# A change to a kernel

A Trainium2 kernel in raw Bass. Each change is traced through the code before it is run; then its result is given, and at the end why.

## The inputs

From the reference program:

~~~python
D_MODEL = 1024
BATCH = 1
SEQ = 1024
DEPTH = 1
N_META = 16
HG_HEADS = 8
HG_DK = 128
HG_DV = D_MODEL // HG_HEADS
HG_KWIDTH = HG_HEADS * HG_DK
HG_VWIDTH = HG_HEADS * HG_DV
CHUNK = 64
SUB = 16
POOL_WINDOWS = (2, 4, 8, 16)
POOL_GROUPS = len(POOL_WINDOWS)
POOL_WIDTH = D_MODEL
POOL_GDIM = POOL_WIDTH // POOL_GROUPS
EPS = 1e-6
IN_SIZES = (HG_KWIDTH, HG_KWIDTH, HG_VWIDTH, HG_VWIDTH, POOL_WIDTH, POOL_WIDTH, D_MODEL, D_MODEL)
IN_COLS = sum(IN_SIZES)
kernel_name = 'hybrid_hgrn2_pool_block'
_drawn_inputs = setup_inputs
def setup_inputs(seed: int = 0) -> dict:
    key = jax.random.key(seed)
    ks = jax.random.split(key, 13)
    nrm = jax.random.normal
    d = D_MODEL
    f32 = jnp.float32
    return {
        'x': nrm(ks[0], (BATCH, SEQ, d), f32),
        'meta_tokens': nrm(ks[1], (N_META, d), f32),
        'norm_w': 1.0 + 0.02 * nrm(ks[2], (DEPTH, d), f32),
        'w_in': nrm(ks[3], (DEPTH, d, IN_COLS), f32) * d ** -0.5,
        'b_in': 0.01 * nrm(ks[4], (DEPTH, IN_COLS), f32),
        'lb_logits': 0.1 * nrm(ks[5], (DEPTH + 1, HG_KWIDTH), f32),
        'hg_norm_w': 1.0 + 0.02 * nrm(ks[6], (DEPTH, HG_VWIDTH), f32),
        'pool_w': nrm(ks[7], (DEPTH, POOL_GROUPS, POOL_GDIM, POOL_GDIM), f32) * POOL_GDIM ** -0.5,
        'pool_scale': 1.0 + 0.02 * nrm(ks[8], (DEPTH, POOL_WIDTH), f32),
        'w_down_hg': nrm(ks[9], (DEPTH, HG_VWIDTH, d), f32) * HG_VWIDTH ** -0.5,
        'w_down_pool': nrm(ks[10], (DEPTH, POOL_WIDTH, d), f32) * POOL_WIDTH ** -0.5,
        'w_out': nrm(ks[11], (DEPTH, d, d), f32) * d ** -0.5,
        'final_norm_w': 1.0 + 0.02 * nrm(ks[12], (d,), f32),
    }
def setup_inputs(seed=0):
    import zlib
    import numpy as np
    out = dict(_drawn_inputs(seed))
    spreads = {}
    factors = {'meta_tokens': 4.583,
     'norm_w': 3.662,
     'b_in': 6.119,
     'hg_norm_w': 8.0,
     'pool_scale': 8.0,
     'final_norm_w': 2.89}
    for name, (base, spread) in spreads.items():
        noise = np.random.default_rng([zlib.crc32(name.encode()), seed]).standard_normal(out[name].shape)
        drawn = base * np.exp(spread * noise) if base else spread * noise
        out[name] = jnp.asarray(drawn.astype(out[name].dtype))
    for name, factor in factors.items():
        out[name] = (out[name] * factor).astype(out[name].dtype)
    return out
~~~

## The kernel

This version passes the check below. Parts that the changes do not touch are left out, as marked.

~~~python
from contextlib import ExitStack
import concourse.bass as bass
from concourse import mybir
ALU = mybir.AluOpType
ACT = mybir.ActivationFunctionType
AX = mybir.AxisListType
F32 = mybir.dt.float32
F32R = mybir.dt.float32r
U8 = mybir.dt.uint8
P = 128
D = 1024
NK = D // P
SEQ = 1024
META = 16
L = META + SEQ
HEADS = 8
CHUNKS = SEQ // P
LEVELS = 7
STEPS = 6
HALF = 512
KH = NK // 2
# ... lines 22 to 29 left out
EARLY = 2
EARLY_SUMS = [(p, s) for p in range(EARLY) for s in (S1, S2, S4)]
RING = 4
RAWS = 3
# ... lines 34 to 48 left out
P_POOL, P_MM, P_MH, P_DH, P_DP = 18, 26, 28, 32, 36
LAST = N_PAIRS - 1
ORDER = [(0, 0), (0, 1), (1, 0), (1, 1)] + [(p, i) for i in (5, 3, 2, 4, 6) for p in range(EARLY)]
ORDER += [(p, i) for p in range(2, N_PAIRS) for i in range(PRODUCTS)]
POS = {key: n for n, key in enumerate(ORDER)}
# ... lines 54 to 57 left out
COPY_ORDER = [(p, c) for c in (1, 5, 2) for p in range(EARLY)]
COPY_ORDER += [(p, c) for p in range(2, N_PAIRS) for c in (1, 2, 5)]
COPIED = {key: n + 1 for n, key in enumerate(COPY_ORDER)}
META_PAIRS = [p for p in range(N_PAIRS) if PAIRS[p][0] in ("FV", "U")]
META_AT = {p: n for n, p in enumerate(META_PAIRS)}
META_IN = {p: 1 if p >= 18 else 0 for p in META_PAIRS}
# ... lines 64 to 73 left out
GROUP = 32
GROUPS = P // GROUP
# ... lines 76 to 100 left out
def hybrid_block(nc, x, meta, norm_w, wstream, pool_w, b_in, lb_logits, hg_norm_w, pool_scale, final_norm_w, out):
    names = ExitStack()
    with names:
        sem_names = [
            "params_loaded", "logits_loaded", "norm_row_loaded", "x_loaded0", "x_loaded1", "x_loaded2", "x_loaded3",
            "x_loaded4", "early_loaded", "third_begun0", "third_begun1", "third_made0", "third_made1", "fifth_made",
            "raw_loaded0", "raw_loaded1", "raw_loaded2", "lb_shifted", "lb_exp", "consts_made", "masks_made",
# ... lines 108 to 114 stand in the diff
            "gates_done", "gs_made", "gate_done", "spill_made", "spill_stored0", "spill_stored1", "spill_stored2",
            "spill_stored3", "window_made", "p_hi", "pooled_done", "pgs_made", "pgate_done", "pw_loaded", "pw_hi", "pw_lo", "mix_mm", "c_made",
            "c_stored0", "c_stored1", "c_stored2", "c_stored3",
# ... lines 118 to 124 left out
        S = {n: names.enter_context(nc.semaphore(n)) for n in sem_names}
        tokens = x
        here = [16512]
        def at(name, shape, dtype, offset=None):
            size = 4 if dtype != U8 else 1
            for n in shape[1:]:
                size *= n
            if offset is None:
                offset = here[0]
                here[0] += (size + 31) // 32 * 32
            assert offset + size <= 229368, (name, offset + size)
            return nc.alloc_sbuf_tensor_at(name, shape, dtype, offset=offset)
# ... lines 137 to 148 left out
        r_hi = [at(f"r_hi{n}", [P, KH, HALF], F32R, R_AT + n * 16384) for n in range(7)]
        r_lo = [at(f"r_lo{n}", [P, KH, HALF], F32R, R_AT + n * 16384 + 8192) for n in range(7)]
        v6_whole = b11_whole = at("b11_whole", [P, KH, HALF], F32, R_AT + R_V4 * 16384)
        r_lo_f = [at(f"r_lo_f{n}", [P, KH, HALF], F32, R_AT + n * 16384 + 8192) for n in range(7)]
        here[0] = R_AT + 7 * 16384
        ring_at = here[0]
# ... lines 155 to 161 stand in the diff
        first = at("first", [P, HALF], F32)
        second = at("second", [P, HALF], F32)
        fifth = at("fifth", [P, HALF], F32)
        work = here[0]
        hm = at("hm", [P, 2, KH, GROUP], F32)
# ... lines 167 to 171 left out
        mask = at("mask", [P, MASKS, GROUP], U8)
        qx = at("qx", [P, 2, SEQ], F32)
        qt, qr = qx[:, 0, :], qx[:, 1, :]
        scratch = here[0]
        kt = at("kt", [P, L], F32)
        tree = at("tree", [P, L], F32)
# ... lines 178 to 185 stand in the diff
        qq = at("qq", [P, CHUNKS, 3 * 64], F32, st_at)
        ek_at = here[0]
        ek = at("ek", [P, SEQ], F32)
        mask1 = at("mask1", [P, MASKS, 64], F32, ek_at)
        att_near = at("att_near", [P, CHUNKS, GROUP], F32, work + 51712)
        mt = at("mt", [P, 2 * P], F32, work + 52736)
        stack = at("stack", [P, META], F32, work + 53760)
        assert here[0] <= work + 51712
        xsq = at("xsq", [P, D], F32, scratch - 8192)
        xin = [at(f"xin{n}", [P, D], F32, (scratch, scratch + 4096, scratch + 8192, fg_at, scratch - 4096)[n])
               for n in range(5)]
        raw_early = at("raw_early", [P, D], F32, vt_at)
        b12_whole = at("b12_whole", [P, KH, HALF], F32, R_AT + R_V7 * 16384)
        sums_early = [at(f"sum_early{n}", [P, HALF], F32, scratch + 4160 + 2048 * n) for n in range(4)]
        nw = at("nw", [P, D], F32, scratch + 12288)
        hrow = at("hrow", [P, 2, D], F32, scratch + 16384)
# ... lines 202 to 223 left out
        b11, b12, b21, b22, v5 = (at(f"stage{n}", [P, KH, HALF], F32, work + 8192 * n) for n in range(5))
# ... lines 225 to 241 left out
        row = at("row", [P, 2, D], F32, work)
        z1 = at("z1", [P, 2, HALF], F32, work + 8192)
        fnw = at("fnw", [P, D], F32, work + 12288)
# ... lines 245 to 250 left out
        acc = [names.enter_context(nc.psum_tensor(f"acc{n}", [P, HALF], F32)) for n in range(4)]
        levels = names.enter_context(nc.psum_tensor("levels", [P, 2, HALF], F32))
        lev, small = levels[:, 0, :], levels[:, 1, :]
        miscs = names.enter_context(nc.psum_tensor("miscs", [P, 2, HALF], F32))
        misc = (miscs[:, 0, :], miscs[:, 1, :])
        VM, KM, KVM = slice(128, 256), slice(256, 384), slice(384, 512)
        h_banks = ((misc[0], misc[1]), (lev, small))
        mix_banks = (lev, small, misc[0], misc[1])
# ... lines 259 to 266 left out
        raw_loaded = (S["raw_loaded0"], S["raw_loaded1"], S["raw_loaded2"])
# ... lines 268 to 277 left out
        def tile_of(i):
            return (META, 0) if i == 0 else (P, (i - 1) % 4 * P)
        def out_bank(v):
            return acc[(LAST + 1) % 2 if v % 4 == 0 else LAST % 2 if v % 4 == 3 else v % 4 + 1]
# ... lines 282 to 287 left out
        def sums_before(p):
            return len(EARLY_SUMS) + 4 * (p - EARLY)
        def sum_made(p, s):
            return EARLY_SUMS.index((p, s)) + 1 if p < EARLY else sums_before(p) + SUM_MADE[s]
        def bank_of(p, i):
            if p == 1 and i in (3, 5):
                return lev
            return acc[p % 2] if i in (0, 2, 4, 6) else acc[2] if i == 1 else acc[3]
        def quarter(p, n, t):
            kind = PAIRS[p][0]
            s, sm = slice(t * HALF, (t + 1) * HALF), slice(META + t * HALF, META + (t + 1) * HALF)
# ... lines 299 to 314 left out
            return m[2 * (p - P_DP) + n][:, s]
        def meta_part(p, n):
            return (fg, vt)[n][:, 0:META] if PAIRS[p][0] == "FV" else uu[:, n, 0:META]
# ... lines 318 to 323 stand in the diff
        def raw_half(p, n, half):
            return raw[(2 * p + n) % RAWS][:, half * HALF:(half + 1) * HALF]
        def operand(o):
# ... lines 327 to 329 left out
            return raw_half(p, 1, 1) if i == 6 else raw_half(p, 0, i)
        def raw_count(p, n):
            return 16 * ((2 * p + n) // RAWS + 1)
        def level_view(t, m, h):
            return t.rearrange("p (b h j) -> p b h j", h=2, j=1 << m)[:, :, h, :]
        def tree_at(m):
            if m == 0:
                return fg[:, :], META
# ... lines 338 to 340 left out
            return tree[:, lo:lo + n], (META >> m) if with_meta else 0
# ... lines 342 to 344 left out
        def pooled_at(g, k):
            return pool_buffers(g, k)[(WINDOWS[g].bit_length() - 1) % 2][:, META:L]
# ... lines 347 to 362 left out
        def _(sp):
            def load_raw(b):
                if b >= RAWS:
                    p, n = divmod(b - RAWS, 2)
                    if p < N_PAIRS:
                        sp.wait_ge(S["sums_made"], sums_before(max(p + 1, EARLY)))
                        sp.wait_ge(S["w_lo"], POS[p, 6 if n else 1] + 1)
                        if p in META_AT:
                            sp.wait_ge(S["meta_mm"], META_AT[p] + 1)
                    else:
                        sp.wait_ge(S["wo_lo"], b - RAWS - 2 * N_PAIRS + 1)
                sp.dma_start(raw[b % RAWS][:, :], wstream[b]).then_inc(raw_loaded[b % RAWS], 16)
# ... lines 375 to 378 left out
            sp.dma_start(xin[0][0:META, :], meta[:, :]).then_inc(x_loaded[0], 16)
# ... lines 380 to 426 left out
            for n, t in enumerate(T_ORDER):
                sp.wait_ge(S["row_right_done"], n + 1)
                sp.dma_start(out[t * P:(t + 1) * P, HALF:D], row[:, n % 2, HALF:D]).then_inc(right_stored[n % 2], 16)
# ... lines 430 to 433 left out
        def _(pool):
# ... lines 435 to 439 left out
            for n in range(GROUPS):
                steps.mark(pool.affine_select(out=stack[:, :], in_=stack[:, :], compare_op=ALU.not_equal, fill=1.0,
                                              base=-n * GROUP, pattern=[[-1, META]], channel_multiplier=1))
# ... lines 443 to 449 left out
            def x_rstd(i):
                rows = META if i == 0 else P
# ... lines 452 to 465 left out
            def spread_masks():
# ... lines 467 to 469 left out
                for g in range(GROUPS):
                    rows = slice(g * GROUP, (g + 1) * GROUP)
                    pool.tensor_copy(mask[rows, 0, :], whole[rows, rows])
                    ins = pool.tensor_copy(mask[rows, 2:MASKS, 0:16], mask1[rows, 2:MASKS, g * 16:(g + 1) * 16])
                ins.then_inc(S["masks_spread"], 1)
# ... lines 475 to 501 left out
            x_rstd(6)
            x_rstd(7)
            x_rstd(8)
# ... lines 505 to 510 stand in the diff
            def store_a(r):
                for t in range(2):
                    pool.wait_ge(S["a_made"], 2 * r + t + 1)
# ... lines 514 to 563 left out
            for v in range(CHUNKS):
                residual(v)
                if v == 4:
                    pool.wait_ge(S["m_lo"], len(M_SPLITS))
                    pool.dma_start(fnw[:, :], final_norm_w[0:1, :].to_broadcast([P, D])).then_inc(S["fnw_loaded"], 16)
# ... lines 569 to 573 left out
        def _(act):
            steps = Steps(act, S["act_step"])
            act.dma_start(nw[:, :], norm_w[0:1, :].to_broadcast([P, D])).then_inc(S["norm_row_loaded"], 16)
            act.dma_start(logits[:, :, :], lb_logits[:, :, :]).then_inc(S["logits_loaded"], 16)
            def high(o):
                p, i = ORDER[o]
                if i in SUM_OF:
                    if p < EARLY and i == 4:
                        act.wait_ge(third_made[p], 16)
                    else:
                        act.wait_ge(S["sums_made"], sum_made(p, SUM_OF[i]))
                else:
                    n = 1 if i == 6 else 0
                    act.wait_ge(raw_loaded[(2 * p + n) % RAWS], raw_count(p, n))
                after(act, S["mm_done"], o - RING + 1)
                act.activation(w_hi[o % RING][:, :], operand(o), ACT.Copy).then_inc(S["w_hi"], 1)
# ... lines 590 to 597 left out
            def meta_tile():
                act.wait_ge(S["h_tr"], 1)
                lower, upper = banks_of(0, META)
                act.wait_ge(S["hm_cleared"], 1)
                act.activation(hm[:, 0, :, 0:META], lower, ACT.Copy)
                act.activation(hm[:, 1, :, 0:META], upper, ACT.Copy).then_inc(S["hm_copied"], 1)
            def first_tile(i):
                act.wait_ge(S["h_tr"], i + 1)
                lower, upper = banks_of(i, P)
                c = slice((i - 1) * P, i * P)
                act.activation(r_hi[R_B11][:, :, c], lower, ACT.Copy).then_inc(S["h_hi"], 1)
                act.activation(r_hi[R_B21][:, :, c], upper, ACT.Copy)
                act.activation(r_lo_f[R_V4][:, :, c], upper, ACT.Copy).then_inc(S["h_copied"], 1)
            def second_tile(i):
                act.wait_ge(S["h_tr"], i + 1)
                lower, upper = banks_of(i, P)
                c = slice((i - 5) * P, (i - 4) * P)
                act.activation(r_hi[R_B22][:, :, c], upper, ACT.Copy).then_inc(S["h_hi"], 1)
                act.activation(b12_whole[:, :, c], lower, ACT.Copy)
                act.activation(r_lo_f[R_V7][:, :, c], upper, ACT.Copy).then_inc(S["h_copied"], 1)
            def v6_high(n):
                c = slice(n * 2 * P, (n + 1) * 2 * P)
                act.wait_ge(S["v6_made"], n + 1)
                act.activation(r_hi[R_V6][:, :, c], v6_whole[:, :, c], ACT.Copy).then_inc(S["v6_hi"], 1)
            def v5_high(n):
                c = slice(n * 2 * P, (n + 1) * 2 * P)
                act.wait_ge(S["v5_made"], 2 * n + 2)
                act.activation(r_hi[R_V5][:, :, c], r_lo_f[R_V6][:, :, c], ACT.Copy).then_inc(S["v5_hi"], 1)
            def v7_high(n):
                c = slice(n * 2 * P, (n + 1) * 2 * P)
                act.wait_ge(S["v7_made"], n + 1)
                act.activation(r_hi[R_V7][:, :, c], r_lo_f[R_V7][:, :, c], ACT.Copy).then_inc(S["v7_hi"], 1)
            def v4_high(n):
                c = slice(n * 2 * P, (n + 1) * 2 * P)
                act.wait_ge(S["v4_made"], n + 1)
                act.activation(r_hi[R_V4][:, :, c], r_lo_f[R_V4][:, :, c], ACT.Copy).then_inc(S["v4_hi"], 1)
            def copy_first(p):
                act.wait_ge(S["mm_done"], POS[p, 0] + 1)
# ... lines 636 to 638 left out
            def copy_second(p):
                act.wait_ge(S["mm_done"], POS[p, 2] + 1)
                if p == 1:
                    act.wait_ge(S["h_tr"], CHUNKS + 1)
                elif p:
                    act.wait_ge(S["added"], ADDED[p - 1, 12])
                leave(second_of(p)[:, :], bank_of(p, 2)[:, :], bias_of(p, 0)).then_inc(S["copied"], 1)
            def copy_early_fifth(p):
                act.wait_ge(S["mm_done"], POS[p, 5] + 1)
# ... lines 648 to 650 left out
            def copy_fifth(p):
                act.wait_ge(S["mm_done"], POS[p, 3] + 1)
# ... lines 653 to 658 left out
            def last_quarter(p):
                kind, g = PAIRS[p][0], (p - P_POOL) // 2
                act.wait_ge(S["mm_done"], POS[p, 6] + 1)
# ... lines 662 to 685 left out
                elif kind in ("QM", "MM", "MH"):
                    if p == 1:
                        act.wait_ge(S["h_tr"], CHUNKS + 1)
# ... lines 689 to 717 left out
            def extra(p, x):
                if (p, x) in SPILL_AT:
                    spill(p, x)
                elif PAIRS[p][0] == "PG":
                    pool_gate(p, x)
            def meta_copy(p):
                act.wait_ge(S["meta_mm"], META_AT[p] + 1)
                after(act, S["mt_turned"], META_AT[p])
                act.activation(mt[:, :], acc[3][:, 0:2 * P], ACT.Copy).then_inc(S["mt_copied"], 1)
            def meta_place(p, n):
                act.wait_ge(S["mt_turned"], META_AT[p] + 1)
                g = (p - P_POOL) // 2
                if PAIRS[p][0] == "FV":
                    if n:
                        after(act, S["v_tr"], p // 2)
                    elif p:
                        act.wait_ge(S["level_done"], (p // 2 - 1) * STEPS + 1)
                elif g:
                    act.wait_ge(S["window_made"], 2 * g)
                else:
                    uu_free(act)
                act.activation(meta_part(p, n), turned(p, n), ACT.Identity, bias=bias_of(p, n)) \
                    .then_inc(S["meta_placed"], 1)
            def during(p, i):
                if i == 0:
                    extra(p - 1, 2)
                    last_quarter(p - 1)
                elif i == 1:
                    copy_first(p)
                    if p in META_AT and META_IN[p] == 0:
                        meta_copy(p)
                elif i == 2 and p in META_AT and META_IN[p] == 1:
                    meta_copy(p)
                elif i == 3:
                    copy_second(p)
                    extra(p, 0)
                elif i == 4:
                    copy_fifth(p)
                elif i == 5 and p in META_AT:
                    meta_place(p, 0)
                elif i == 6:
                    extra(p, 1)
                    if p in META_AT:
                        meta_place(p, 1)
                if POS[p, i] + 3 < N_PROD:
                    high(POS[p, i] + 3)
            def prepare_even(r):
                act.wait_ge(S["added"], ADDED[qg(r), 12])
                after(act, S["kv_mm"], r)
                if r == 0:
                    act.wait_ge(S["masks_spread"], 1)
                even = level_view(ek[:, :], 0, 0)
                steps.mark(act.activation(even, level_view(qr, 0, 0), ACT.Copy))
            def prepare_odd(r):
                odd = level_view(ek[:, :], 0, 1)
                act.wait_ge(S["qt_made"], r + 1)
                act.activation(odd, level_view(qt, 0, 1), ACT.Copy)
                steps.settle()
                fours = qr.rearrange("p (b j) -> p b j", j=4)
                act.activation(fours[:, :, 2:3], fours[:, :, 1:2], ACT.Copy).then_inc(S["prepared"], 1)
            def gate_sigmoids(j):
                act.wait_ge(S["added"], ADDED[fv(j), 12])
                act.wait_ge(S["meta_placed"], 2 * META_AT[fv(j)] + 1)
# ... lines 781 to 783 left out
            def gates(j):
                one = slice(j, j + 1)
                steps.settle()
                act.activation(kt[:, :], kt[:, :], ACT.Copy, scale=one_minus_lb[:, one])
                act.activation(fg[:, :], fg[:, :], ACT.Identity, scale=one_minus_lb[:, one], bias=lb[:, one]) \
# ... lines 789 to 797 stand in the diff
                by_chunk = att[:, :].rearrange("p (c t) -> p c t", c=CHUNKS)
                for g in range(GROUPS):
                    rows = slice(g * GROUP, (g + 1) * GROUP)
                    ins = act.activation(by_chunk[rows, :, rows], att_near[rows, :, :], ACT.Copy)
                ins.then_inc(S["near_spread"], 1)
            def copy_k(r):
# ... lines 804 to 810 stand in the diff
                    ins = act.activation(vv[:, q * HALF:(q + 1) * HALF], misc[q][:, :], ACT.Square)
                ins.then_inc(S["o_squared"], 1)
            def gate_sigmoid(r, p):
# ... lines 814 to 828 left out
            high(0)
            first_tile(4)
            high(1)
# ... lines 832 to 834 left out
            high(2)
# ... lines 836 to 839 left out
            high(3)
            second_tile(7)
            second_tile(8)
            meta_copy(0)
            high(4)
            copy_first(1)
            high(5)
            v5_high(0)
            high(6)
# ... lines 849 to 851 left out
            high(7)
# ... lines 853 to 855 left out
            high(8)
            high(9)
            v7_high(0)
            v7_high(1)
            high(10)
            copy_second(0)
            meta_place(0, 0)
            high(11)
            copy_second(1)
            v4_high(0)
            v4_high(1)
            high(12)
            high(13)
            last_quarter(0)
            high(14)
            high(15)
            act.wait_ge(S["lb_made"], 1)
# ... lines 873 to 886 stand in the diff
                    prepare_even(r)
# ... lines 888 to 899 stand in the diff
                for i in range(5):
                    during(q, i)
                    if i == 3:
# ... lines 903 to 907 left out
                during(q, 5)
                gate_sigmoid(r, q)
                during(q, 6)
                square_o(r)
            def pooled_high(g, k):
                act.wait_ge(S["window_made"], 2 * g + k + 1)
                after(act, S["mix_mm"], 4 * g)
                act.activation(p_hi[:, k, :], pooled_at(g, k), ACT.Copy).then_inc(S["p_hi"], 1)
            def pool_weights_high(g):
                act.wait_ge(S["pw_loaded"], 16 * g + 16)
                after(act, S["mix_mm"], 4 * g)
                act.activation(pw_hi[:, :], pw[:, :], ACT.Copy).then_inc(S["pw_hi"], 1)
# ... lines 920 to 924 left out
            for p in range(P_POOL, P_MH):
                for i in range(PRODUCTS):
                    during(p, i)
                    g = (p - P_POOL) // 2
# ... lines 929 to 940 left out
            def operand_high(f, i):
                act.wait_ge(S["mm_done"], POS[(P_DH, P_DP)[f] - 1, i] + 1)
# ... lines 943 to 946 left out
                act.activation(r_hi[i][:, :, :], STAGED[i][:, :, :], ACT.Copy).then_inc(S["r_hi"], 1)
            for p in range(P_MH, LAST):
                for i in range(PRODUCTS):
                    during(p, i)
# ... lines 951 to 959 left out
            def out_high(q):
                n, k = divmod(q, 4)
                b = 2 * N_PAIRS + q
                act.wait_ge(raw_loaded[b % RAWS], 16 * (b // RAWS + 1))
                act.wait_ge(S["mm_done"], POS[LAST, 0] + 1 if n == 0 else N_PROD)
                act.activation(wo_hi[n][:, 2 * k:2 * k + 2, :], raw[b % RAWS][:, :].rearrange("p (k n) -> p k n", k=2),
                               ACT.Copy).then_inc(S["wo_hi"], 1)
            def m_high(k, t):
                n = M_SPLIT_AT[k, t]
                act.wait_ge(S["m_made"], M_MADE[k, t])
                if k < 6:
                    act.wait_ge(S["mm_done"], POS[LAST, 2 + k // 2] + 1)
                s = slice(t * HALF, (t + 1) * HALF)
                act.activation(m_hi[k][:, s], m[k][:, s], ACT.Copy).then_inc(S["m_hi"], 1)
# ... lines 974 to 990 left out
            during(LAST, 6)
            m_high(6, 1)
            last_quarter(LAST)
# ... lines 994 to 1001 left out
            def root_z(n):
                act.wait_ge(S["z_squared"], CHUNKS + n + 1)
                act.wait_ge(S["z_left_mean"], n - ROOT_FROM + 1)
                act.activation(z_root[:, n:n + 1], z_ss[:, 1, T_ORDER[n]:T_ORDER[n] + 1], ACT.Sqrt, scale=1.0 / D,
                               bias=z_left[:, n:n + 1]).then_inc(S["z_root"], 1)
            for v in range(2 * CHUNKS):
# ... lines 1008 to 1014 left out
                if v >= CHUNKS:
# ... lines 1016 to 1019 left out
                    act.activation(row[:, n % 2, 0:HALF], zz[:, t, :], ACT.Copy, scale=z_rs[:, n:n + 1]) \
# ... lines 1021 to 1024 left out
        def _(pe):
# ... lines 1026 to 1033 left out
            def operands_ready(p, i):
                pe.wait_ge(S["w_lo"], POS[p, i] + 1)
                if p == 0 and i == 0:
                    pe.wait_ge(S["b11_lo"], 4)
# ... lines 1038 to 1046 left out
                    pe.wait_ge(S["r_lo"], 7 * ((p - P_DH) // 4) + i + 1)
            def meta_turn(p):
                pe.wait_ge(S["mt_copied"], META_AT[p] + 1)
# ... lines 1050 to 1068 stand in the diff
                if part == 0:
                    if i == 0:
                        after(pe, S["c21_done"], p - 1)
                        if p > 1 and p - 1 in META_AT:
                            pe.wait_ge(S["meta_placed"], 2 * META_AT[p - 1] + 2)
                    elif i == 1:
                        bank_b_free(p)
                    elif i == 2:
                        pe.wait_ge(S["copied"], COPIED[p, 1])
                        if p in META_AT and p and META_IN[p] == 0:
                            meta_turn(p)
                    elif i == 3 and p < EARLY:
                        pe.wait_ge(S["copied"], COPIED[p, 5])
                    elif i == 3:
                        pe.wait_ge(S["added"], ADDED[p - 1, 12])
                        if p in META_AT:
                            pe.wait_ge(S["mt_copied"], META_AT[p] + 1)
                            if META_IN[p] == 1:
                                meta_turn(p)
                    elif i == 5 and p < EARLY:
                        pe.wait_ge(S["mt_copied"], 1)
                    elif i == 4:
                        pe.wait_ge(S["copied"], COPIED[p, 2])
                    elif i == 5:
# ... lines 1093 to 1096 left out
                elif p in META_AT and p and i == META_IN[p]:
# ... lines 1098 to 1100 left out
                elif (p, i) == (1, 5):
                    meta_turn(0)
                for k in (2 * part, 2 * part + 1):
                    w = slice(k * P, (k + 1) * P)
                    ins = three(bank[:, :], (w_hi[slot][:, w], w_lo[slot][:, w]), (r_hi[i][:, k, :], r_lo[i][:, k, :]),
                                i in (0, 1, 5 if p < EARLY else 3) and k == 0, k == KH - 1, True)
# ... lines 1107 to 1111 left out
            def h_transposes(i):
                rows = META if i == 0 else P
                pe.wait_ge(S["h_row"], i + 1)
                if i == 2:
                    pe.wait_ge(S["hm_copied"], 1)
# ... lines 1117 to 1123 left out
                ins.then_inc(S["h_tr"], 1)
            def v_transposes(r):
# ... lines 1126 to 1128 left out
                pe.wait_ge(S["meta_placed"], 2 * META_AT[p] + 2)
                after(pe, S["a_made"], 2 * r)
                for c in range(CHUNKS):
                    pe.transpose(misc[c // 4][:, (c % 4) * P:(c % 4 + 1) * P],
                                 vt[:, META + c * P:META + (c + 1) * P], ident[:, :])
                pe.transpose(small[0:META, VM], vt[:, 0:META], ident[:, :]).then_inc(S["v_tr"], 1)
            def step(r, i):
# ... lines 1136 to 1140 left out
                for c in range(CHUNKS):
                    if m <= 4:
                        for g in range(GROUPS):
                            t = slice(c * P + g * GROUP, c * P + (g + 1) * GROUP)
# ... lines 1145 to 1162 left out
            def k_transposes(r):
# ... lines 1164 to 1167 left out
                pe.transpose(small[0:META, KM], kt[:, 0:META], ident[:, :]).then_inc(S["k_tr"], 1)
            def k_times_v(r):
                pe.wait_ge(S["k_copied"], r + 1)
# ... lines 1171 to 1193 left out
            def keep_warm(n):
                for _ in range(n):
                    pe.matmul(acc[1][:, 0:P], ident[:, :], ident[:, :], start=True, stop=True)
# ... lines 1197 to 1222 left out
            for j in range(1, HEADS + 1):
                r = j - 1
                for n in range(2 * PRODUCTS):
# ... lines 1226 to 1243 left out
                        step(r, 2)
                    half(p, i, 0)
                    if n == (0 if r else 3):
                        step(r, 0)
                    elif n == 4 and r == 0:
                        step(r, 1)
                    elif n == 3:
                        o_transposes(r - 1)
                    half(p, i, 1)
            for p in range(P_POOL, N_PAIRS):
                for i in range(PRODUCTS):
                    if i == (6 if p == P_MM else 5) and p % 2 == 0 and P_POOL < p <= P_MM:
                        mixing((p - P_POOL) // 2 - 1)
                    half(p, i, 0)
                    if p == P_POOL and i == 3:
# ... lines 1259 to 1281 left out
        def _(dve):
# ... lines 1283 to 1285 left out
            dve.memset(hm[:, :, :, :], 0.0).then_inc(S["hm_cleared"], 1)
            def x_mean(i):
                rows = META if i == 0 else P
                dve.wait_ge(S["x_squared"], i + 1)
                dve.tensor_scalar(x_ms[0:rows, i:i + 1], x_ss[0:rows, i:i + 1], 1.0 / D, EPS, ALU.mult, ALU.add) \
                    .then_inc(S["x_mean"], 1)
            def h_row(i):
                rows = META if i == 0 else P
                dve.wait_ge(S["x_rstd"], i + 1)
                after(dve, S["h_tr"], i - 1)
                dve.scalar_tensor_tensor(hrow[0:rows, i % 2, :], xin[xin_slot(i)][0:rows, :], x_rs[0:rows, i:i + 1],
                                         nw[0:rows, :], ALU.mult, ALU.mult).then_inc(S["h_row"], 1)
            def banks_of(i):
                return [b[:, :].rearrange("p (k t) -> p k t", k=KH) for b in h_banks[i % 2]]
            def b11_low(i):
# ... lines 1301 to 1303 left out
                dve.tensor_tensor(r_lo[R_B11][:, :, c], lower, r_hi[R_B11][:, :, c].bitcast(F32), ALU.subtract) \
                    .then_inc(S["b11_lo"], 1)
# ... lines 1306 to 1358 left out
            def low(o):
                dve.wait_ge(S["w_hi"], o + 1)
                dve.tensor_tensor(w_lo[o % RING][:, :], operand(o), w_hi[o % RING][:, :].bitcast(F32), ALU.subtract) \
                    .then_inc(S["w_lo"], 1)
            def early_sum(p, s):
# ... lines 1364 to 1366 left out
                if s == S1:
                    dve.wait_ge(raw_loaded[2 * p], 16)
# ... lines 1369 to 1371 left out
                    else:
                        dve.wait_ge(raw_loaded[1], 16)
# ... lines 1374 to 1381 left out
            def weight_sums(p):
                for n in range(2):
                    dve.wait_ge(raw_loaded[(2 * p + n) % RAWS], raw_count(p, n))
                a11, a12, a21, a22 = raw_half(p, 0, 0), raw_half(p, 0, 1), raw_half(p, 1, 0), raw_half(p, 1, 1)
                done = S["sums_made"]
                dve.wait_ge(S["w_lo"], (POS[0, 4] if p == EARLY else POS[p - 1, 5]) + 1)
# ... lines 1388 to 1393 left out
            def quarter_free(p, x):
# ... lines 1395 to 1404 left out
                elif kind == "QM" and n == 1:
                    dve.wait_ge(S["h_tr"], CHUNKS + 1)
# ... lines 1407 to 1431 left out
            def add_11(p):
                quarter_free(p, 0)
                dve.wait_ge(S["mm_done"], POS[p, 1] + 1)
                dve.wait_ge(S["copied"], COPIED[p, 1])
                dve.tensor_tensor(quarter(p, 0, 0), bank_of(p, 1)[:, :], first[:, :], ALU.add).then_inc(S["added"], 1)
            def add_22(p):
                quarter_free(p, 1)
                dve.wait_ge(S["mm_done"], POS[p, 4] + 1)
# ... lines 1440 to 1445 left out
            def add_12(p):
                quarter_free(p, 2)
                dve.wait_ge(S["mm_done"], POS[p, 3 if p < EARLY else 5] + 1)
                dve.wait_ge(S["copied"], COPIED[p, 2])
                dve.tensor_tensor(quarter(p, 0, 1), bank_of(p, 5)[:, :], second_of(p)[:, :], ALU.add).then_inc(S["added"], 1)
            def early_fifth(p):
                dve.wait_ge(S["mm_done"], POS[p, 3] + 1)
# ... lines 1453 to 1455 left out
            def ahead(p, i):
                if POS[p, i] + 3 < N_PROD:
                    low(POS[p, i] + 3)
            def prepare(r):
# ... lines 1460 to 1462 left out
                dve.tensor_tensor(qt, qr, fg[:, META:L], ALU.mult).then_inc(S["qt_made"], 1)
# ... lines 1464 to 1496 left out
            def level(r, m):
                now, x0 = tree_at(m)
                up, _ = tree_at(m + 1)
                pairs = now if m <= 3 else now[:, x0:]
                pairs = pairs.rearrange("p (b h) -> p b h", h=2)
                dve.wait_ge(S["level_mm"], r * STEPS + (STEP_LEVEL.index(m) + 1))
                if m == 0:
                    after(dve, S["near_spread"], r)
                steps.mark(dve.tensor_tensor(up, pairs[:, :, 0], pairs[:, :, 1], ALU.mult))
                j = 1 << m
                keys = kt[:, :] if m <= 3 else kt[:, META:L]
                nb = (L if m <= 3 else SEQ) >> (m + 1)
                ks = level_view(keys, m, 0)
                entries(m, lambda: dve.tensor_tensor(ks, ks, pairs[:, :, 1:2].to_broadcast([P, nb, j]), ALU.mult))
                queries = now[:, x0:].rearrange("p (b h) -> p b h", h=2)
                qs = level_view(qt, m, 1)
                ins = dve.tensor_tensor(qs, qs, queries[:, :, 0:1].to_broadcast([P, SEQ >> (m + 1), j]), ALU.mult)
                if m == 1:
                    steps.mark(ins)
                    if r == 0:
                        for x in (1, 3):
                            dve.wait_ge(spill_stored[x], 16)
                    ins = spread_queries()
                ins.then_inc(S["level_done"], 1)
                steps.settle()
# ... lines 1522 to 1646 left out
            low(1)
# ... lines 1648 to 1652 left out
            low(2)
# ... lines 1654 to 1659 left out
            low(3)
# ... lines 1661 to 1665 left out
            low(4)
# ... lines 1667 to 1670 left out
            low(5)
# ... lines 1672 to 1674 left out
            low(6)
# ... lines 1676 to 1678 left out
            low(7)
            v6_low(0)
            low(8)
            v6_low(1)
            low(9)
# ... lines 1684 to 1687 left out
            low(10)
            v4_sum(0)
            low(11)
# ... lines 1691 to 1695 left out
            low(12)
# ... lines 1697 to 1700 left out
            low(13)
            add_12(1)
            low(14)
            low(15)
            weight_sums(2)
            low(16)
            dve.wait_ge(S["masks_spread"], 1)
            prepare(0)
            for j in range(1, HEADS + 1):
                p, q, r = fv(j), qg(j), j - 1
                ahead(p, 0)
                if r:
                    mean_o(r - 1)
                if r:
                    level(r, 0)
                ahead(p, 1)
                if r:
                    normalise_o(r - 1)
                else:
                    level(r, 0)
                add_11(p)
                if r:
                    gate(r - 1, 0)
                ahead(p, 2)
                level(r, 1)
                ahead(p, 3)
                if r:
                    gated_o(r - 1)
                ahead(p, 4)
                add_22(p)
                weight_sums(p + 1)
                ahead(p, 5)
                levels_2_and_3(r)
                add_12(p)
                ahead(p, 6)
                ahead(q, 0)
                level(r, 4)
                ahead(q, 1)
                add_11(q)
                level(r, 5)
                ahead(q, 2)
                level(r, 6)
                ahead(q, 3)
                ahead(q, 4)
# ... lines 1745 to 1747 left out
                ahead(q, 5)
                gate(r, 1)
                add_12(q)
                ahead(q, 6)
                if j < HEADS:
                    prepare(j)
            def during(p, i):
                if i == 2:
                    add_11(p)
                elif i == 5:
                    add_22(p)
                elif i == 6:
                    add_12(p)
                ahead(p, i)
                if i == 5 and p < LAST:
                    weight_sums(p + 1)
            def window_adds(g, k, n0, n1):
                bufs, p = pool_buffers(g, k), P_POOL + 2 * g
                if n0 == 0:
                    dve.wait_ge(S["added"], ADDED[p, 12])
                    dve.wait_ge(S["c21_done"], p + 1)
                    dve.wait_ge(S["meta_placed"], 2 * META_AT[p] + k + 1)
# ... lines 1770 to 1782 left out
            def pooled(g, k):
# ... lines 1784 to 1787 left out
                dve.scalar_tensor_tensor(tmp, s[:, META:L], 1.0 / w, uu[:, k, META:L], ALU.mult, ALU.subtract) \
# ... lines 1789 to 1978 left out
            def out_low(q):
# ... lines 1980 to 1982 left out
                dve.wait_ge(S["mm_done"], POS[LAST, 1] + 1 if n == 0 else N_PROD)
# ... lines 1984 to 2104 left out
~~~

## The check

Each version is built for the chip and then run in the instruction-level simulator with its race detector on. The run must end, and the outputs must be finite and agree with the reference within bounds. A version can fail by a data race, a semaphore race, a deadlock, NaN or inf, wrong values, a read of memory that it has not written, or a refusal by the build. The simulator fills memory that was never written with NaN and refuses most reads of bytes that still belong to an earlier tile.

## Change 1, to the kernel above

~~~diff
--- before.py
+++ after.py
@@ -108,7 +108,7 @@
             "masks_spread", "near_spread", "pool_step", "vec_step", "act_step", "bias_made", "lb_made",
             "x_squared", "x_mean", "x_rstd", "h_row", "h_tr", "h_hi", "h_copied", "h_lo", "v5_made", "v5_hi",
             "v5_lo", "v6_made", "v6_hi", "v6_lo", "v7_made", "v7_hi", "v7_lo", "v4_made", "v4_hi", "v4_lo",
-            "hm_cleared", "hm_copied", "b11_lo",
+            "hm_cleared", "meta_cleared", "hm_copied", "b11_lo",
             "sums_made", "w_hi", "w_lo", "wo_hi", "wo_lo", "mm_done", "copied", "added", "c21_done", "meta_mm", "mt_copied", "mt_turned", "meta_placed",
             "qt_made", "prepared", "v_tr", "v_copied", "level_mm", "level_done", "k_tr", "k_copied", "kv_mm",
             "state_done", "o_mm", "o_squared", "o_mean", "o_rstd", "o_normed", "o_tr", "a_made", "a_stored0", "a_stored1",
@@ -155,7 +155,8 @@
         w_hi = [at(f"w_hi{n}", [P, KH * P], F32R, ring_at + n * 4096) for n in range(RING)]
         w_lo = [at(f"w_lo{n}", [P, KH * P], F32R, ring_at + n * 4096 + 2048) for n in range(RING)]
         here[0] = ring_at + RING * 4096
-        raw = [at(f"raw{n}", [P, D], F32) for n in range(RAWS)]
+        raws = at("raws", [P, RAWS, D], F32)
+        raw = [raws[:, n, :] for n in range(RAWS)]
         sums_at = here[0]
         sums = [at(f"sum{n}", [P, HALF], F32) for n in range(4)]
         snaps_at = here[0]
@@ -178,8 +179,8 @@
         gt = at("gt", [P, SEQ], F32)
         gs = at("gs", [P, HALF], F32)
         vv = at("vv", [P, SEQ], F32)
-        vm = at("vm", [META, P], F32)
-        km = at("km", [META, P], F32)
+        vm = at("vm", [P, P], F32)
+        km = at("km", [P, P], F32)
         st_at = here[0]
         st = at("st", [P, SEQ], F32)
         prod = at("prod", [P, HALF], F32)
@@ -318,6 +319,8 @@
         def turned(p, n):
             bank = misc[0] if p == 0 else acc[(p + 1) % 2]
             return bank[:, n * META:(n + 1) * META]
+        def meta_place_of(p, n):
+            return n if 2 * p % RAWS < (2 * p + 1) % RAWS else 1 - n
         def bias_of(p, n):
             mat, blk = PAIRS[p][1 + n]
             return None if isinstance(mat, str) else bias[:, blk, mat:mat + 1]
@@ -505,6 +508,10 @@
             make_third(0)
             make_third(1)
             spread_masks()
+            pool.wait_ge(S["masks_spread"], 1)
+            pool.wait_ge(S["h_tr"], CHUNKS + 1)
+            pool.memset(vm[:, :], 0.0)
+            pool.memset(km[:, :], 0.0).then_inc(S["meta_cleared"], 1)
             def o_rstd(r):
                 pool.wait_ge(S["o_mean"], r + 1)
                 pool.tensor_tensor(o_rs[:, :], o_ms[:, :], minus_half[:, 0:CHUNKS], ALU.pow).then_inc(S["o_rstd"], 1)
@@ -789,9 +796,11 @@
                     .then_inc(S["gates_done"], 1)
             def copy_v(r):
                 act.wait_ge(S["v_tr"], r + 1)
+                if r == 0:
+                    act.wait_ge(S["meta_cleared"], 1)
                 for q in range(2):
                     act.activation(vv[:, q * HALF:(q + 1) * HALF], misc[q][:, :], ACT.Copy)
-                act.activation(vm[:, :], small[0:META, VM], ACT.Copy).then_inc(S["v_copied"], 1)
+                act.activation(vm[0:META, :], small[0:META, VM], ACT.Copy).then_inc(S["v_copied"], 1)
             def spread_near(r):
                 act.wait_ge(S["level_done"], r * STEPS + 4)
                 after(act, S["o_mm"], r)
@@ -804,7 +813,7 @@
                 act.wait_ge(S["k_tr"], r + 1)
                 for q in range(2):
                     act.activation(ek[:, q * HALF:(q + 1) * HALF], misc[q][:, :], ACT.Copy)
-                act.activation(km[:, :], small[0:META, KM], ACT.Copy).then_inc(S["k_copied"], 1)
+                act.activation(km[0:META, :], small[0:META, KM], ACT.Copy).then_inc(S["k_copied"], 1)
             def square_o(r):
                 act.wait_ge(S["o_mm"], r + 1)
                 for q in range(2):
@@ -873,14 +882,12 @@
             gate_sigmoids(0)
             high(16)
             copy_first(2)
+            meta_copy(2)
             gates(0)
             prepare_even(0)
             high(17)
             prepare_odd(0)
-            extra(1, 1)
-            meta_place(0, 1)
-            extra(1, 2)
-            last_quarter(1)
+            high(18)
             for j in range(1, HEADS + 1):
                 p, q, r = fv(j), qg(j), j - 1
                 if r:
@@ -888,12 +895,14 @@
                     prepare_odd(r)
                     during(p, 0)
                     during(p, 1)
-                else:
-                    if META_IN[p] == 0:
-                        meta_copy(p)
-                    high(POS[p, 1] + 3)
-                for i in range(2, 5):
-                    during(p, i)
+                during(p, 2)
+                during(p, 3)
+                if r == 0:
+                    extra(1, 1)
+                    meta_place(0, 1)
+                    extra(1, 2)
+                    last_quarter(1)
+                during(p, 4)
                 copy_v(r)
                 during(p, 5)
                 during(p, 6)
@@ -1050,19 +1059,22 @@
                 if p:
                     pe.wait_ge(S["c21_done"], p)
                 for n in range(2):
-                    ins = pe.matmul(turned(p, n), mt[:, n * P:(n + 1) * P], stack[:, :], start=True, stop=True)
+                    place = meta_place_of(p, n)
+                    ins = pe.matmul(turned(p, n), mt[:, place * P:(place + 1) * P], stack[:, :], start=True, stop=True)
                 ins.then_inc(S["mt_turned"], 1)
             def meta_product(p):
                 if p:
                     pe.wait_ge(S["added"], ADDED[p - 1, 12])
                 else:
                     pe.wait_ge(S["hm_copied"], 1)
+                slots = [(2 * p + n) % RAWS for n in range(2)]
                 for n in range(2):
-                    pe.wait_ge(raw_loaded[(2 * p + n) % RAWS], raw_count(p, n))
-                    for h in range(2):
-                        for k in range(KH):
-                            ins = pe.matmul(acc[3][k * GROUP:(k + 1) * GROUP, n * P:(n + 1) * P], hm[:, h, k, :],
-                                            raw_half(p, n, h)[:, k * P:(k + 1) * P], start=h == 0, stop=h == 1)
+                    pe.wait_ge(raw_loaded[slots[n]], raw_count(p, n))
+                both = raws[:, min(slots):max(slots) + 1:max(slots) - min(slots), :]
+                for h in range(2):
+                    for k in range(KH):
+                        ins = pe.matmul(acc[3][k * GROUP:(k + 1) * GROUP, 0:2 * P], hm[:, h, k, :],
+                                        both[:, :, h * HALF + k * P:h * HALF + (k + 1) * P], start=h == 0, stop=h == 1)
                 ins.then_inc(S["meta_mm"], 1)
             def half(p, i, part):
                 slot, bank = POS[p, i] % RING, bank_of(p, i)
~~~

### Trace

1. The diff, hunk by hunk.
 - Adds semaphore `meta_cleared`.
 - `raw[0..2]` become views of one tensor `raws` [P, 3, 1024].
 - `vm` and `km` grow from 16 to 128 partitions, with the same 512 bytes per partition.
 - Adds `meta_place_of(p, n)`.
 - Pool waits for `masks_spread` 1 and `h_tr` 9, clears `vm` and `km`, and increments `meta_cleared`.
 - `copy_v(0)` waits for `meta_cleared`, and both meta copies write rows 0:META.
 - The ACT preamble gains `meta_copy(2)` and `high(18)` and loses `extra(1, 1)`, `meta_place(0, 1)`, `extra(1, 2)` and `last_quarter(1)`.
 - In the ACT loop at j=1, those four calls now stand after `during(p, 3)`.
 - `meta_turn` picks the half of `mt` by place. `meta_product` writes 256 columns of `acc[3]` per matmul from two slots of `raws`.

2. `raws` layout. Three slots of 4096 bytes follow each other from the same offset; 4096 is a multiple of 32, so the old `at` calls gave the same addresses. `sums_at` does not move.

3. Slots in `meta_product`.
 - p=0: slots 0, 1; slice 0:2:1.
 - p=2: 4%3=1, 5%3=2; slice 1:3:1.
 - p=4: 8%3=2, 9%3=0; slice 0:3:2, giving slots 0 and 2. Here n=0 sits in slot 2, so it lands in columns 128:256, and `meta_place_of(4, 0)` returns 1 because 2<0 is false. `meta_turn` reads `mt[:, 128:256]` for n=0, which matches.
 - p=18: 36%3=0, 37%3=1, the same as p=0.
 Each column group still gets h=0 with start and h=1 with stop.

4. Is the new moving operand legal? `both[:, :, a:a+128]` is [128, 2, 128]: dim 0 walks partitions and the later steps stay inside the tensor's row. It covers 256 columns, below 512. The output is 256 fp32 in one bank, 1024 bytes. The output is written as [32, 256] and the moving operand as [128, 2, 128]; the element counts agree, but whether the builder compares shapes dimension by dimension is not shown. That remains a small build risk.

5. Are the slots loaded and kept? Both `raw_loaded` waits come before the first matmul. `load_raw` holds reuse with `meta_mm >= META_AT[p] + 1` for both blocks of a meta pair, and the increment is on the last matmul. Matmuls complete in program order, so the overwrite is ordered.

6. Start bits. k walks the four quadrants of `acc[3]`; each quadrant gets one start at h=0, then h=1 accumulates. Formerly two groups followed each other in each quadrant; now there is one. Nothing clears a partial sum, because all h=0 matmuls precede the h=1 ones and each start touches only its own quadrant.

7. The Pool clear. `vm` lies in the region that `xin`, `nw` and `hrow` overlay. `h_tr` 9 means the PE has transposed all nine tiles, hence every `h_row` is done. `masks_spread` 1 covers the mask copies. `copy_v(0)` waits for `meta_cleared` before writing `vm`, and `copy_k(0)` comes later on the same ACT queue, so `km` is covered too. The k_times_v lines that would use the extra rows are left out.

8. The ACT reorder. First the counts. `ORDER` starts with 4 entries plus 5×2=10, so POS[2,0]=14, POS[2,1]=15, POS[2,2]=16, POS[2,3]=17. At j=1, p=`fv(1)`: the preamble `copy_first(2)` and the skipped `during(p, 0)` and `during(p, 1)` fit p=2. `meta_copy(2)` indexes META_AT[2], so pair 2 is a meta pair with META_IN[2]=0.
 The new ACT order is: `copy_first(2)`, `meta_copy(2)`, `gates(0)`, `prepare_even(0)`, `high(17)`, `prepare_odd(0)`, `high(18)`, `during(2,2)`, `during(2,3)`, then `extra(1,1)`, `meta_place(0,1)`, `extra(1,2)`, `last_quarter(1)`, then `during(2,4)`.

9. Are the highs complete? `during(2,1)` would have issued high(15+3)=high(18), which is now in the preamble. `during(2,2)` issues high(19), and `during(2,3)` issues high(20). Sequence 16, 17, 18, 19, 20: no gap and no repeat.

10. What does `during(2,3)` wait for? It begins with `copy_second(2)`, whose first line is `act.wait_ge(S["mm_done"], POS[p, 2] + 1)`, that is `mm_done >= 17`. Product (2,2) must therefore be finished on the PE before ACT passes this point. Its other wait, `added >= ADDED[1,12]`, is met by `add_12(1)`, which DVE issues before `low(14)`.

11. What does the PE need for product (2,2)? In `half(2, 2, 0)` the branch `elif i == 2` waits `copied >= COPIED[2, 1]`, met by `copy_first(2)`. Then, because `p in META_AT and p and META_IN[p] == 0`, it calls `meta_turn(2)` before any matmul of that product. `meta_turn(2)` waits `mt_copied >= META_AT[2] + 1 = 2`, met by the earlier `meta_copy(2)`, and then runs `if p: pe.wait_ge(S["c21_done"], p)`, that is `c21_done >= 2`.

12. Who brings `c21_done` to 2? The increment stands in left-out lines, so its meaning is taken from its users. `half(p, 0, 0)` waits `c21_done >= p-1` before reusing `acc[p % 2]`, whose last products are those of pair p-2; the DVE waits `c21_done >= p+1` for pair p's quarters to be complete. Both fit one increment per pair at `last_quarter(p)`, so the value 2 belongs to `last_quarter(1)`. This also agrees with the memory: `turned(2, n)` is in `acc[(2+1)%2]` = `acc[1]`, where product (1,6) sits until `last_quarter(1)` reads it. `last_quarter(0)` accounts only for the first count.

13. Could `last_quarter(1)` run elsewhere? The preamble call is removed. `during(p, 0)` with p=2 would call it, but that is skipped for r=0. The only remaining issue for pair 1 is after `during(p, 3)` in the j=1 pass, and an engine's stream meets its waits in program order.

14. The cycle closes. ACT stands in `copy_second(2)` at `mm_done >= 17`; the PE stands in `meta_turn(2)` at `c21_done >= 2` with `mm_done` at 16; the instruction that would raise `c21_done` is behind ACT's wait. No other engine raises `mm_done`. In the former order `last_quarter(1)` preceded `during(2, 2)`, so the loop was open.

15. Do later places matter? `copy_v(0)`, `during(2,4)` and all outputs come after the blocked point. The deferred `meta_place(0,1)` and the spills of pair 1 sit behind the same wait, and `v_transposes(0)`, which waits for `meta_placed` 2, cannot be passed either.

16. Weighing. The build risk of step 4 would come first but nothing printed supports a refusal. The slot arithmetic and the clearing order hold. The circular wait between ACT and PE does not depend on timing, so the run is expected to stop with both queues blocked, before any output tile is stored.

Verdict before the run: it deadlocks (chance of passing: 4 in 100).

### Result

The version deadlocked.

~~~text
DeadlockException: Deadlock detected!
simulate(): machine quiescent with 41 timeline(s) still parked — deadlock:
  core 0 I-1203: parked on SemWait { wait: SyncWait { sync_type: semaphore, id: 157, ant_name: Some("mm_done"), wait_mode: sem_ge_imm, wait_value: Some(17), wait_reg: None }, receive_overhead_ns: 4 }
  core 0 I-253: parked on SemWait { wait: SyncWait { sync_type: semaphore, id: 154, ant_name: Some("w_lo"), wait_mode: sem_ge_imm, wait_value: Some(21), wait_reg: None }, receive_overhead_ns: 0 }
  core 0 I-3579: parked on SemWait { wait: SyncWait { sync_type: semaphore, id: 160, ant_name: Some("c21_done"), wait_mode: sem_ge_imm, wait_value: Some(2), wait_reg: None }, receive_overhead_ns: 29 }
~~~

## Trying a fix

Steps 10 to 14 found this. `mm_done` 17 is ACT in `copy_second(2)`; `c21_done` 2 is the PE in `meta_turn(2)`, ahead of product (2,2). The `w_lo` 21 wait fits SP's `load_raw`, POS[2,6] + 1, a follower. `last_quarter(1)` must precede `during(p, 3)`.

~~~diff
--- before.py
+++ after.py
@@ -897,5 +897,4 @@
                     during(p, 1)
                 during(p, 2)
-                during(p, 3)
                 if r == 0:
                     extra(1, 1)
@@ -903,4 +902,5 @@
                     extra(1, 2)
                     last_quarter(1)
+                during(p, 3)
                 during(p, 4)
                 copy_v(r)
~~~

ACT already passed `during(p, 2)` in the failed run, so `high(19)` and its `mm_done` 16 did not need `last_quarter(1)`. The four calls now raise `c21_done` to 2 before `copy_second(2)` asks for product (2,2), and no count changes. What stays untested is later: the slice over slots 0 and 2 at pair 4, the cleared rows of `vm` and `km`, and left-out spill waits. A pass is more likely than not. Chance of passing: 77 in 100.

The patched version passed the check.

The run confirms that ending the circular wait is enough for the whole program to pass in the simulator; the patched version was not run on a chip. This cures the fault. It gives up part of the deferral: the four calls still stand behind `high(18)` and `during(p, 2)`, but no longer behind `copy_second(2)`. The try's "must precede" is too strong: `if p in META_AT and p and META_IN[p] == 0:` could instead turn pair 2 after product (2, 2).

## Why change 1 failed

The deciding rule comes from the code: a stream cannot pass its own unmet wait, so an increment that another engine needs may not stand behind a wait that the other engine can satisfy only after it has received that increment. The passing kernel was protected by `last_quarter(1)` standing before the loop.

A chip would hang too, since the Trainium skill's page on debugging hangs lists an unsatisfiable set of semaphore waits as a cause.

The trace in hindsight. Steps 10 to 14 decided it, and they hold. Step 12 inferred the `c21_done` increment from its users, because the body of `last_quarter` is left out; the parked waits and the pass of the patched version fit that inference. Step 7's placing of `vm` holds: the printed sizes from `scratch` on put `vm` at `scratch + 18560` and `km` at `scratch + 19072`, both inside `hrow`. Step 4's doubt about the [128, 2, 128] operand against a 256-column output is settled for the build: the program reached the simulator, and the patched version passed with that operand unchanged.

To carry over. When a drain such as `last_quarter` is moved later in one engine's stream, list every wait now ahead of it and check that the product each needs does not stand, in the other engine's stream, behind a wait for the count that the drain gives, directly or through a third engine.
